# A change to a kernel

A Trainium2 kernel in Tile. Each change is traced through the code before it is run; then its result is given, and at the end why.

## The inputs

From the reference program:

~~~python
D_MODEL = 1024
BATCH = 1
SEQ = 1024
DEPTH = 1
CONV_WIDTH = D_MODEL // 2
RWKV_WIDTH = D_MODEL - CONV_WIDTH
RWKV_HEAD = 64
RWKV_HEADS = RWKV_WIDTH // RWKV_HEAD
CONV_K = 31
DECAY_LORA = 64
A_LORA = 64
GATE_LORA = 160
D_FF = 2816
FFN_CONV_K = 3
N_RWKV_IN = 3 * RWKV_WIDTH + DECAY_LORA + A_LORA + GATE_LORA
N_IN = 2 * CONV_WIDTH + N_RWKV_IN
RWKV_SPLITS = (RWKV_WIDTH, 2 * RWKV_WIDTH, 3 * RWKV_WIDTH,
               3 * RWKV_WIDTH + DECAY_LORA, 3 * RWKV_WIDTH + DECAY_LORA + A_LORA)
RMS_EPS = 1e-6
LN_EPS = 1e-5
LNX_EPS = 64e-5
kernel_name = 'hymba_conformer_rwkv7_convffn_adaln'
_drawn_inputs = setup_inputs
def setup_inputs(seed: int = 0) -> dict:
    key = jax.random.key(seed)
    ks = jax.random.split(key, 32)
    L = DEPTH
    nrm = lambda k, shape, s: jax.random.normal(k, shape, jnp.float32) * s
    return {
        'x': nrm(ks[0], (BATCH, SEQ, D_MODEL), 1.0),
        'c': nrm(ks[1], (BATCH, D_MODEL), 1.0),
        'ada_w': nrm(ks[2], (L, D_MODEL, 6 * D_MODEL), 0.5 * D_MODEL ** -0.5),
        'ada_b': nrm(ks[3], (L, 6 * D_MODEL), 0.02),
        'mix_pre_g': 1.0 + nrm(ks[4], (L, D_MODEL), 0.05),
        'mix_post_g': 1.0 + nrm(ks[5], (L, D_MODEL), 0.05),
        'w_in': nrm(ks[6], (L, D_MODEL, N_IN), D_MODEL ** -0.5),
        'conv_dw_w': nrm(ks[7], (L, CONV_K, CONV_WIDTH), CONV_K ** -0.5),
        'conv_dw_b': nrm(ks[8], (L, CONV_WIDTH), 0.02),
        'conv_ln_g': 1.0 + nrm(ks[9], (L, CONV_WIDTH), 0.05),
        'conv_ln_b': nrm(ks[10], (L, CONV_WIDTH), 0.02),
        'rwkv_mu': jax.random.uniform(ks[11], (L, N_RWKV_IN), jnp.float32),
        'w0': jax.random.uniform(ks[12], (L, RWKV_WIDTH), jnp.float32, minval=-5.0, maxval=1.0),
        'w2': nrm(ks[13], (L, DECAY_LORA, RWKV_WIDTH), 0.5 * DECAY_LORA ** -0.5),
        'a0': nrm(ks[14], (L, RWKV_WIDTH), 0.5),
        'a2': nrm(ks[15], (L, A_LORA, RWKV_WIDTH), 0.5 * A_LORA ** -0.5),
        'g2': nrm(ks[16], (L, GATE_LORA, RWKV_WIDTH), GATE_LORA ** -0.5),
        'k_k': 0.85 + nrm(ks[17], (L, RWKV_WIDTH), 0.05),
        'k_a': 1.0 + nrm(ks[18], (L, RWKV_WIDTH), 0.05),
        'r_k': nrm(ks[19], (L, RWKV_HEADS, RWKV_HEAD), 0.1),
        'lnx_g': 1.0 + nrm(ks[20], (L, RWKV_WIDTH), 0.05),
        'lnx_b': nrm(ks[21], (L, RWKV_WIDTH), 0.02),
        'w_out': nrm(ks[22], (L, D_MODEL, D_MODEL), D_MODEL ** -0.5),
        'ffn_pre_g': 1.0 + nrm(ks[23], (L, D_MODEL), 0.05),
        'ffn_post_g': 1.0 + nrm(ks[24], (L, D_MODEL), 0.05),
        'w_up': nrm(ks[25], (L, D_MODEL, 2 * D_FF), D_MODEL ** -0.5),
        'ffn_dw_w': nrm(ks[26], (L, FFN_CONV_K, 2 * D_FF), FFN_CONV_K ** -0.5),
        'ffn_dw_b': nrm(ks[27], (L, 2 * D_FF), 0.02),
        'w_down': nrm(ks[28], (L, D_FF, D_MODEL), D_FF ** -0.5),
    }
def setup_inputs(seed=0):
    import zlib
    import numpy as np
    out = dict(_drawn_inputs(seed))
    spreads = {}
    factors = {'mix_pre_g': 2.736,
     'mix_post_g': 3.394,
     'conv_dw_b': 7.297,
     'conv_ln_g': 15.844,
     'conv_ln_b': 38.348,
     'w2': 4.748,
     'k_k': 34.796,
     'k_a': 4.057,
     'lnx_g': 19.837,
     'lnx_b': 52.64,
     'ffn_pre_g': 2.963,
     'ffn_post_g': 4.189,
     'ffn_dw_b': 7.504}
    for name, (base, spread) in spreads.items():
        noise = np.random.default_rng([zlib.crc32(name.encode()), seed]).standard_normal(out[name].shape)
        drawn = base * np.exp(spread * noise) if base else spread * noise
        out[name] = __import__('jax').numpy.asarray(drawn.astype(out[name].dtype))
    for name, factor in factors.items():
        out[name] = (out[name] * factor).astype(out[name].dtype)
    return out
~~~

## The kernel

This version passes the check below. Parts that the changes do not touch are left out, as marked.

~~~python
import math
import numpy as np
import concourse.bass as bass
import concourse.tile as tile
from concourse import mybir
F32 = mybir.dt.float32
F32R = mybir.dt.float32r
AF = mybir.ActivationFunctionType
ALU = mybir.AluOpType
PSUM = bass.MemoryType.PSUM
DRAM = bass.MemoryType.DRAM
P = 128
D = 1024
T = 1024
HT = 512
NK = D // P
QT = HT // 2
CW = 512
NQ = 7
NFF = 2816
NU = NFF // P
NM = 2 * NU
KC = 31
DEC = math.exp(-0.5)
# ... lines 25 to 33 left out
NPV = _n
# ... lines 35 to 40 left out
NCC = _m
# ... lines 42 to 56 left out
def build(nc, tc, I, O):
    V, S, G, TE = nc.vector, nc.scalar, nc.gpsimd, nc.tensor
    cp = tc.alloc_tile_pool(name="const", bufs=1)
    wp = tc.alloc_tile_pool(name="w", bufs=3)
    dr = tc.alloc_tile_pool(name="dr", bufs=1, space=DRAM)
    hp = tc.alloc_tile_pool(name="hp", bufs=8)
    x0p = tc.alloc_tile_pool(name="x0p", bufs=1)
    def slot(pool, tag, name, n=HT, bufs=1, dt=F32):
        return pool.tile([P, n], dt, name=f"{tag}_{name}", tag=tag, bufs=bufs)
    x0 = [slot(x0p, "x", f"0_{k}", bufs=8) for k in range(NK)]
    pv = cp.tile([P, NPV], F32, name="pv")
    cst = cp.tile([P, NCC], F32, name="cst")
    w2a2 = cp.tile([P, 512], F32, name="w2a2")
# ... lines 70 to 77 left out
    def col(name, j=0, n=1):
        o = _cols[name] + j
        return pv[:, o:o + n]
    def cc(name, n):
        return cst[:, _cc[name]:_cc[name] + n]
# ... lines 83 to 85 left out
    ones, hind = cc("ones", 1), cc("hind", 2)
    EPS_RMS, EPS_LN, EPS_LNX = 1e-6, 1e-5, 64e-5
    small = cp.tile([P, 6], F32, name="small")
# ... lines 89 to 91 left out
    om = cp.tile([P, 15], F32, name="om")
    V.tensor_scalar(om, col("mu", 0, 15), -1.0, 1.0, ALU.mult, ALU.add)
    V.tensor_scalar(oka, col("k_a", 0, 4), -0.5, 1.0, ALU.mult, ALU.add)
    mod = cp.tile([P, 48], F32, name="mod")
    sc = cp.tile([P, 8], F32, name="sc")
    V.tensor_scalar(sc, col("c", 0, 8), 0.5, None, ALU.mult)
    th = mod[:, 0:8]
    S.activation(th, sc, AF.Tanh, bias=ZERO)
# ... lines 100 to 103 left out
    carry_q = cp.tile([P, 15], F32, name="carry_q")
    carry_z = cp.tile([P, NM, 2], F32, name="carry_z")
    ps_pool = tc.alloc_tile_pool(name="ps", bufs=1, space=PSUM)
    def bank(name, tag="s", bufs={"m": 2, "s": 1, "w": 2, "c": 1, "y": 1, "v": 1}):
        return ps_pool.tile([P, 512], F32, name=name, tag=tag, bufs=bufs[tag])
    def weight(src, name, n=512, pool=wp, bufs=3, e=G):
        w = slot(pool, "w", name, n, bufs)
        nc.sync.dma_start(w, src)
        hi = slot(pool, "wh", name, n, bufs, F32R)
        S.copy(hi, w)
        lo = slot(pool, "wl", name, n, bufs, F32R)
        e.tensor_tensor(lo, w, hi.bitcast(F32), ALU.subtract)
        return hi, lo
    spare, rate = iter(()), 1
    def project(ps, src, x, name, n=P, k0=0, k1=None, *args):
        K = len(x)
        for k0 in range(k0, k1 or K, 4):
            kn = min(4, K - k0)
            wh, wl = weight(src[:, k0 * n:(k0 + kn) * n], f"{name}_{k0}", kn * n, *args)
            for _ in range(rate):
                next(spare, None)
            for k in range(k0, k0 + kn):
                o = slice((k - k0) * n, (k - k0 + 1) * n)
                xh, xl = x[k]
                TE.matmul(ps, wh[:, o], xh, start=k == 0, stop=False)
                TE.matmul(ps, wh[:, o], xl, start=False, stop=False)
                TE.matmul(ps, wl[:, o], xh, start=False, stop=k == K - 1)
    def rstd(acc, name, rhs, nh, scale, epsv, guard=None, tag="x", b="m"):
        cps = bank(f"c_{name}", b)
        accs = acc if isinstance(acc, list) else [acc]
        n = 4 * nh * len(accs)
        for i in range(4 * len(accs)):
            TE.matmul(cps[:, i * nh:(i + 1) * nh], accs[i // 4][:, i % 4 * P:(i % 4 + 1) * P], rhs, start=True, stop=True)
        return rstd_of(cps, name, n, scale, epsv, guard, tag)
    def rstd_of(cps, name, n, scale, epsv, guard=None, tag="x"):
        r = cp.tile([P, n], F32, name=f"r_{name}", tag=f"rs{tag}", bufs=1 if n > 8 else 2)
        x = cp.tile([P, n], F32, name=f"rx_{name}", tag=f"rx{tag}", bufs=1)
        if guard is None:
            V.tensor_scalar(x, cps[:, :n], scale, epsv, ALU.mult, ALU.add)
        else:
            V.tensor_scalar(x, cps[:, :n], scale, guard * guard, ALU.mult, ALU.max)
        G.tensor_tensor(r, x, MHALF.broadcast_to([P, n]), ALU.pow)
        return r
    class Squares:
        def __init__(self, name, K, b):
            self.name, self.K, self.k, self.ps = name, K, 0, bank(f"c_{name}", b)
        def add(self, sq):
            for i in range(4):
                TE.matmul(self.ps[:, i:i + 1], sq[:, i * P:(i + 1) * P], ones, start=self.k == 0 and i == 0,
                          stop=self.k == self.K - 1 and i == 3, skip_group_check=True)
            self.k += 1
        def rstd(self):
            return rstd_of(self.ps, self.name, 4, 1.0 / D, EPS_RMS)
    def bcast(r, name, nh, rx=None, b="m"):
        rb = bank(f"rb_{name}", b)
        if nh > 1:
            rx = rx.rearrange("p (a j) -> p a j", a=4)
            S.copy(rx.rearrange("p a (h j) -> p (a h) j", h=nh), r.unsqueeze(2).broadcast_to([P, 4 * nh, P // nh]))
        for tt in range(4):
            lt = rx[:, tt] if nh > 1 else r[:, tt:tt + 1].broadcast_to([P, P])
            TE.matmul(rb[:, tt * P:(tt + 1) * P], lt, ident, start=True, stop=True)
        return rb
    def h_slot(name, dt=F32R):
        return slot(hp, "hl", name, HT, 9, dt)
    def modulate(x, g, b, name, e=None):
        hh = slot(hp, "hh", name, HT, 8, F32R)
        S.activation(x, x, AF.Identity, scale=g, bias=b)
        S.copy(hh, x)
        hl = h_slot(name)
        (e or G).tensor_tensor(hl, x, hh.bitcast(F32), ALU.subtract)
        return hh, hl
    def scaled(x, rb, g, b, name, vector):
        V.scalar_tensor_tensor(x, x, g, rb, ALU.mult, ALU.mult)
        hh, hl = slot(hp, "hh", name, HT, 8, F32R), None
        if vector:
            S.activation(hh, x, AF.Identity, bias=b)
            hl = h_slot(name)
            V.scalar_tensor_tensor(hl, x, b, hh.bitcast(F32), ALU.add, ALU.subtract)
        else:
            S.activation(x, x, AF.Identity, bias=b)
            S.copy(hh, x)
            hl = h_slot(name)
            G.tensor_tensor(hl, x, hh.bitcast(F32), ALU.subtract)
        return hh, hl
    def load_h(src, name):
        x = h_slot(f"x{name}", F32)
        nc.sync.dma_start(x, src)
        return x
    with first():
        sums = Squares("x0", 8, "m")
        for k in range(8):
            sq = slot(x0p, "sq", f"0{k}", bufs=3)
            S.activation(sq, x0[k], AF.Square, bias=ZERO)
            sums.add(sq)
        rb = bcast(sums.rstd(), "x0", 1)
    gm = mod[:, 8:16]
    def ada_cols(j, src, name, pool, tag, bufs, apool, atag, b="m", share=()):
        acc = slot(apool, atag, name, bufs=2 if share else 1)
        accs = [acc]
        for k in range(NK):
            w = slot(pool, tag, f"ad{name}_{k}", bufs=bufs)
            nc.sync.dma_start(w, src[k])
            if k % 8 in share:
                t = slot(apool, atag + "s", f"{name}_{k}", bufs=4)
                S.activation(t, w, AF.Identity, scale=sc[:, k:k + 1], bias=ZERO)
                if len(accs) == 1:
                    accs.append(t)
                else:
                    G.tensor_tensor(accs[1], accs[1], t, ALU.add)
            elif k == 0:
                V.tensor_scalar(acc, w, sc[:, 0:1], None, ALU.mult)
            else:
                V.scalar_tensor_tensor(acc, w, sc[:, k:k + 1], acc, ALU.mult, ALU.add)
            yield
        ps = bank(f"adr{name}", b)
        if share:
            V.tensor_tensor(acc, acc, accs[1], ALU.add)
        for m in range(4):
            TE.matmul(ps[:, m:m + 1], acc[:, m * P:(m + 1) * P], ones, start=True, stop=True)
        V.tensor_tensor(mod[:, j:j + 4], ps[:, 0:4], col("ada_b", j, 4), ALU.add)
    def ada_rest(groups, slab, ahead, last, b):
        todo = [(g, z, k) for g in groups for z in range(2) for k in range(NK)]
        tiles = {}
        def fetch(i):
            if i < len(todo):
                g, z, k = todo[i]
                tiles[i] = slab(i, f"adb{g}{z}_{k}")
                nc.sync.dma_start(tiles[i], I["ada2"][g, z, k])
        for i in range(ahead):
            fetch(i)
        for i, (g, z, k) in enumerate(todo):
            fetch(i + ahead)
            w, name = tiles.pop(i), f"b{g}{z}"
            if k == 0:
                acc = bank(f"ad{name}", b)
                V.tensor_scalar(acc, w, sc[:, 0:1], None, ALU.mult)
            else:
                o = last(name) if k == NK - 1 else acc
                V.scalar_tensor_tensor(o, w, sc[:, k:k + 1], acc, ALU.mult, ALU.add)
            if k == NK - 1:
                j = 16 + 8 * g + 4 * z
                ps = bank(f"adr{name}")
                for m in range(4):
                    TE.matmul(ps[:, m:m + 1], o[:, m * P:(m + 1) * P], ones, start=True, stop=True)
                V.tensor_tensor(mod[:, j:j + 4], ps[:, 0:4], col("ada_b", j, 4), ALU.add)
            yield
    h = [None] * NK
    started = {}
    def start(z):
        for part in (1, 0):
            j = part * 8 + 4 * z
            for _ in ada_cols(j, I["ada1"][part, z], f"a{part}{z}", x0p, "aw", 16, x0p, "aa", share=(2, 5)):
                pass
            if part == 1:
                V.scalar_tensor_tensor(gm[:, 4 * z:4 * z + 4], mod[:, j:j + 4], 1.0, col("mix_pre_g", 4 * z, 4), ALU.add, ALU.mult)
        for k in range(4 * z, 4 * z + 4):
            i = V.tensor_tensor(x0[k], x0[k], rb, ALU.mult)
            if z:
                tc.keep_in_program_order(i)
        for k in range(4 * z, 4 * z + 4):
            h[k] = modulate(x0[k], gm[:, k:k + 1], mod[:, k:k + 1], f"0_{k}", (V, G)[k % 2])
    with first():
        start(0)
    for i, (m, tag) in enumerate(zip((8, 10, 11, 12, 13, 14), "svwwcy")):
        started[m] = bank(f"p_first{m}", tag)
        project(started[m], I["w_in"][m], h, f"first{m}", P, 0, 4, x0p, 6, (G, V)[i % 2])
    nc.sync.dma_start(w2a2, I["w2a2"])
    with first():
        start(1)
    x0p.release()
    cv = tc.alloc_tile_pool(name="cv", bufs=1, side="right")
    rw = tc.alloc_tile_pool(name="rw", bufs=1, reuse_waits="tile")
    wk = tc.alloc_tile_pool(name="wk", bufs=1, reuse_waits="tile")
    tmp_pool = [rw]
    filler = [iter(())]
    def tmp(name, n=HT, dt=F32):
        return tmp_pool[0].tile([P, HT + 2], dt, name=f"q_{name}", tag="q", bufs=NQ)[:, :n]
    H0, H1 = slice(0, 64), slice(64, 128)
    HS = ((H0, 0), (H1, 1))
    mixed = [[dr.tile([P, HT], F32, name=f"mx{half}_{k}") for k in range(4)] for half in range(2)]
    mixed_r = [dr.tile([P, 4, HT], F32, name=f"mxr{half}") for half in range(2)]
    sd = [dr.tile([2, 4, 8, 64, 64], F32, name=f"sd{i}") for i in range(2)]
    def in_tile(h, m, name, n=P):
        k0 = 4 if m in started else 0
        ps = started.pop(m) if k0 else bank(f"p_{name}", "m")
        project(ps[:n], I["w_in"][m] if n == P else I["w_inl"], h, name, n, k0)
        return ps
    def shifted(ps, half, j, out, n=P):
        q = tmp(f"s{half}_{j}", HT + 1)
        if half == 0:
            G.memset(q[:n, 0:1], 0.0)
        else:
            G.tensor_copy(q[:n, 0:1], carry_q[:n, j:j + 1])
        S.activation(q[:n, 1:], ps[:n], AF.Identity, scale=col("mu", j)[:n], bias=ZERO[:n])
        outs = out if isinstance(out, list) else [out]
        w = HT // len(outs)
        for i, o in enumerate(outs):
            V.scalar_tensor_tensor(o, ps[:n, i * w:(i + 1) * w], om[:n, j:j + 1], q[:n, i * w:(i + 1) * w], ALU.mult, ALU.add)
        if half == 0:
            G.tensor_copy(carry_q[:n, j:j + 1], q[:n, HT:HT + 1])
        next(filler[0], None)
    ud = [[dr.tile([P, HT], F32, name=f"u{half}_{ct}") for ct in range(4)] for half in range(2)]
    def glu(h, half, ct):
        pg = in_tile(h, 2 * ct + 1, f"ug{half}_{ct}")
        sg = tmp(f"sg{half}_{ct}")
        S.activation(sg, pg, AF.Tanh, scale=0.5, bias=ZERO)
        pu = in_tile(h, 2 * ct, f"u{half}_{ct}")
        u = tmp(f"u{half}_{ct}")
        V.scalar_tensor_tensor(u, sg, 1.0, pu, ALU.add, ALU.mult)
        nc.sync.dma_start(ud[half][ct], u)
        next(filler[0], None)
    def conv(half, accs, taps):
        cw = lambda ct, k: col("conv_w", ct * KC + k)
        def load(ct):
            u = slot(cv, "cu3" if ct == 3 else "cu", f"{half}_{ct}", 30 + HT)
            if half == 0:
                G.memset(u[:, 0:30], 0.0)
            else:
                nc.sync.dma_start(u[:, 0:30], ud[0][ct][:, HT - 30:])
            nc.sync.dma_start(u[:, 30:], ud[half][ct])
            accs[ct] = slot(cv, f"cacc{ct}", f"{half}_{ct}")
            return u
        def vector():
            for ct in range(3):
                u, acc = load(ct), bank(f"cv{half}_{ct}", "v")
                yield V.tensor_scalar(acc, u[:, 0:HT], cw(ct, 0), col("conv_b", ct), ALU.mult, ALU.add)
                for k in range(1, KC):
                    o = accs[ct] if k == KC - 1 else acc
                    yield V.scalar_tensor_tensor(o, u[:, k:k + HT], cw(ct, k), acc, ALU.mult, ALU.add)
        def scalar():
            u, acc = load(3), accs[3]
            yield S.activation(acc, u[:, 0:HT], AF.Identity, scale=cw(3, 0), bias=col("conv_b", 3))
            for k in range(1, KC):
                t = slot(cv, "ctmp", f"{half}_{k}", bufs=2)
                i = S.activation(t, u[:, k:k + HT], AF.Identity, scale=cw(3, k), bias=ZERO)
                G.tensor_tensor(acc, acc, t, ALU.add)
                yield i
        v, s = vector(), scalar()
        n = 0
        while n < 3 * KC:
            for j in range(taps):
                i = next(v, None)
                if i is not None and j == 0:
                    tc.keep_in_program_order(i)
                if n % 3 == 0:
                    i = next(s, None)
                    if i is not None:
                        tc.keep_in_program_order(i)
                n += 1
            yield
    def conv_norm(accs, half, b):
        s = slot(cv, "cu", f"s{half}", 30 + HT)[:, :HT]
        V.tensor_tensor(s, accs[0], accs[1], ALU.add)
        V.tensor_tensor(s, s, accs[2], ALU.add)
        V.tensor_tensor(s, s, accs[3], ALU.add)
        mean = bank(f"cm{half}", b)
        TE.matmul(mean, nmean, s, start=True, stop=True)
        s2 = slot(cv, "cu3", f"s2{half}", 30 + HT)[:, :HT]
        for ct in range(4):
            V.tensor_tensor(accs[ct], accs[ct], mean, ALU.add)
            sq = s2 if ct == 0 else slot(cv, "ctmp", f"sq{half}_{ct}", bufs=2)
            S.activation(sq, accs[ct], AF.Square, bias=ZERO)
            if ct:
                G.tensor_tensor(s2, s2, sq, ALU.add)
        rb = bcast(rstd(s2, f"cv{half}", ones, 1, 1.0 / CW, EPS_LN, tag="c", b=b), f"cv{half}", 1, b=b)
        for ct in range(4):
            V.tensor_tensor(accs[ct], accs[ct], rb, ALU.mult)
            t = slot(cv, "ctmp", f"th{half}_{ct}", bufs=2)
            S.activation(t, accs[ct], AF.Tanh, scale=col("ln_g", ct), bias=col("ln_b", ct))
            S.activation(accs[ct], accs[ct], AF.Identity, scale=col("ln_g", ct), bias=col("ln_b", ct))
            V.scalar_tensor_tensor(accs[ct], t, 1.0, accs[ct], ALU.add, ALU.mult)
            nc.sync.dma_start(mixed[half][ct], accs[ct])
    def lora(h, half):
        la = rw.tile([P, HT], F32, name=f"la{half}", tag="la", bufs=2)
        shifted(in_tile(h, 8, f"la{half}"), half, 12, la)
        S.activation(la[:64], la[:64], AF.Tanh, bias=ZERO[:64])
        return la
    def split_in(x, hh, hl):
        S.copy(hh, x)
        V.tensor_tensor(hl, x, hh.bitcast(F32), ALU.subtract)
        return hh, hl
    def split3(t, x, low):
        S.copy(t, x)
        V.tensor_tensor(t[low], x[low], t[low].bitcast(F32), ALU.subtract)
    gated = [dr.tile([P, 4, HT], F32, name=f"gt{half}") for half in range(2)]
    bvd = [dr.tile([P, 4, QT], F32, name=f"bvd{q}") for q in range(4)]
    def gate_in(h, half):
        gd = tmp(f"gd{half}")
        shifted(in_tile(h, 9, f"gd{half}"), half, 13, gd)
        S.activation(gd, gd, AF.Tanh, scale=0.5, bias=ZERO)
        V.tensor_scalar(gd, gd, 0.5, 0.5, ALU.mult, ALU.add)
        gh, gl = split_in(gd, tmp(f"gh{half}", dt=F32R), tmp(f"gl{half}", dt=F32R))
        ge = tmp(f"ge{half}")[:96]
        shifted(in_tile(h, 0, f"ge{half}", 96), half, 14, ge, 96)
        S.activation(ge, ge, AF.Tanh, scale=0.5, bias=ZERO[:96])
        V.tensor_scalar(ge, ge, 0.5, 0.5, ALU.mult, ALU.add)
        e3 = tmp(f"e3{half}", dt=F32R)[:96]
        split3(e3, ge, slice(32, 64))
        return gh, gl, e3
    def gate_out(parts, half):
        gh, gl, e3 = parts
        wh, wl = weight(I["g2a"], f"g2{half}")
        g2b = slot(wp, "w", f"g2b{half}", bufs=3)[:96]
        nc.sync.dma_start(g2b, I["g2b"])
        w3 = slot(wp, "wh", f"g23{half}", HT, 3, F32R)[:96]
        split3(w3, g2b, slice(64, 96))
        for p in range(4):
            gb = bank(f"gt{half}{p}", "m")
            o = slice(p * P, (p + 1) * P)
            TE.matmul(gb, wh[:, o], gh, start=True, stop=False)
            TE.matmul(gb, wh[:, o], gl, start=False, stop=False)
            TE.matmul(gb, wl[:, o], gh, start=False, stop=False)
            TE.matmul(gb, w3[:, o], e3, start=False, stop=True)
            t = tmp(f"gt{half}_{p}")
            S.copy(t, gb)
            nc.sync.dma_start(gated[half][:, p], t)
    v3 = lambda t: t.rearrange("p (c t) -> p c t", c=8)
    flat = lambda t: t.rearrange("p i t -> p (i t)")
    bmask = lambda m, r, k: m[r].unsqueeze(1).broadcast_to([m[r].shape[0], k, 64])
    def shared_slot(tag, name):
        return slot(cv, tag, name).rearrange("p (i t) -> p i t", i=2)
    def v_tiles(half):
        new = lambda q, g: rw.tile([P, 2, QT], F32, name=f"v{2 * half + q}{g}", tag="v", bufs=5)
        t = {(q, g): new(q, g) for q, g in ((0, 0), (0, 1), (1, 0), (1, 1))}
        return [[t[q, g] for q in range(2)] for g in range(2)]
    def in_group(h, half, g, v):
        def new(x, q):
            if half == 0 and g == q == 1:
                return shared_slot({"k": "cacc1", "r": "cacc3"}[x], f"{x}{half}{g}")
            return rw.tile([P, 2, QT], F32, name=f"{x}{2 * half + q}{g}", tag=x, bufs=3)
        kvr = [[new("k", q) for q in range(2)], v, [new("r", q) for q in range(2)]]
        for i in range(2):
            p = 2 * g + i
            for x in range(3):
                shifted(in_tile(h, 10 + 3 * p + x, f"{'kvr'[x]}{half}{p}"), half, (4, 8, 0)[x] + p, [t[:, i] for t in kvr[x]])
        return kvr
    kvd = [[dr.tile([P, 2, 2, QT], F32, name=f"{x}d{g}") for x in "kvr"] for g in range(2)]
    def group_out(h, g):
        for i in range(2):
            p = 2 * g + i
            for x in range(3):
                t = tmp(f"{'kvr'[x]}1{p}")
                shifted(in_tile(h, 10 + 3 * p + x, f"{'kvr'[x]}1{p}"), 1, (4, 8, 0)[x] + p, t)
                nc.sync.dma_start(kvd[g][x][:, :, i], t.rearrange("p (q t) -> p q t", q=2))
    def group_back(q, g):
        kvr = []
        for x in range(3):
            t = rw.tile([P, 2, QT], F32, name=f"{'kvr'[x]}{q}{g}", tag="kvr"[x], bufs=(3, 5, 3)[x])
            nc.sync.dma_start(t, kvd[g][x][:, q % 2])
            kvr.append({q % 2: t})
        return kvr
    class Group:
        pass
    def prep(q, g, kvr, la, pcs, sa):
# ... lines 458 to 476 left out
        ep = rw.tile([P, 8, 65], F32, name=f"ep{n}", tag="ep", bufs=1)
# ... lines 478 to 480 left out
        S.activation(einv, cs, AF.Exp, scale=DEC / 2, bias=ZERO)
# ... lines 482 to 494 left out
        two = lambda name, sh: [wk.tile([P, 4] + sh, F32, name=f"{name}{x}{n}", tag=f"{name}{x}", bufs=3 + x) for x in range(2)]
        s.rkp, s.mq, s.bkt = rkp, mq, bkt = two("rkp", [3, 64]), two("mq", [2, 64]), two("bkt", [P])
        part = lambda t, x: t.rearrange("p (i x c t) -> p x i c t", i=2, x=2, c=2)[:, x]
        pic = lambda t: t.rearrange("p (i c) t -> p i c t", i=2)
        half = lambda t, x: t.rearrange("p (i x c) t -> p x i c t", i=2, x=2)[:, x]
        bk = wk.tile([P, 8, 2, 64], F32, name=f"bk{n}", tag="bk", bufs=2)
# ... lines 501 to 504 left out
        for r, hh in HS:
            V.tensor_tensor(bk[r, :, 1 - hh, :], v3(k)[r], v3(einv)[r], ALU.mult)
        V.scalar_tensor_tensor(a_, a_, 1.0, kkn, ALU.add, ALU.mult)
        for r, hh in HS:
# ... lines 509 to 511 left out
        ps = bank(f"bo{n}")
        TE.matmul(ps, bones, r_, start=True, stop=True)
# ... lines 514 to 516 left out
        s.at = at = wk.tile([P, 8, 64], F32, name=f"at{n}", tag="at", bufs=4)
# ... lines 518 to 527 left out
        for r, hh in HS:
# ... lines 529 to 538 left out
    def inverse(q, sa, sdg):
        ab = wk.tile([P, 272], F32, name=f"ab{q}", tag="rsb", bufs=1)
# ... lines 541 to 544 left out
        dp = wk.tile([P, 528], F32, name=f"dm{q}", tag="dm", bufs=1)
# ... lines 546 to 548 left out
        def blocks(t, n):
            v = t.rearrange("p (b x) -> p b x", x=17 * n)[:, :, 0:16 * n]
            return v.rearrange("p b (s t) -> p b s t", t=16)[:, :, :, 0:n]
# ... lines 552 to 559 left out
        for n in (4, 8):
# ... lines 561 to 563 left out
            for x in range(2):
                t = slot(rw, "t", f"dx{q}_{n}{x}", bufs=2)[:, :j * n ** 3].rearrange("p (j r c s) -> p j r c s", j=j, r=n, c=n)
                for i in range(j):
                    if x == 0:
                        u, v = a2[:, i, 0:n, n:2 * n].rearrange("p s r -> p r s"), d2[:, i, 0:n, 0:n]
                    else:
                        u, v = d2[:, i, n:2 * n, n:2 * n], y[:, i]
                    V.tensor_tensor(t[:, i], u.unsqueeze(2).broadcast_to([P, n, n, n]),
                                    v.rearrange("p s c -> p c s").unsqueeze(1).broadcast_to([P, n, n, n]), ALU.mult)
                if x == 0:
                    y = dp[:, 272:272 + j * n * n].rearrange("p (j r c) -> p j r c", j=j, r=n)
                o = d2[:, :, n:2 * n, 0:n] if x else y
                V.tensor_reduce(out=o, in_=t, op=ALU.add, axis=mybir.AxisListType.X)
        V.tensor_copy(dm[1].rearrange("p s t -> p t s"), dm[0])
# ... lines 578 to 581 left out
    def merge(gs, sdg):
        for s in gs:
            s.dd = dd = wk.tile([P, 2, 8, 64], F32, name=f"dd{s.n}", tag="bk", bufs=2)
            for x in range(2):
                for r, hh in HS:
                    nc.sync.dma_start(dd[r, x], sdg[x, 2 * s.g + hh].rearrange("c r t -> r c t"))
        for s in gs:
            pb = bank(f"pt{s.n}", "w").rearrange("p (c t) -> p c t", c=8)
            for c in range(8):
                for r, hh in HS:
                    TE.matmul(pb[r, c], s.at[r, c], s.dd[r, 0, c], start=True, stop=True)
            S.copy(s.dd[:, 0], pb)
        for st in range(3):
            for s in gs:
                hb = bank(f"hn{s.n}_{st}", "w").rearrange("p (c t) -> p c t", c=8)
                for c in range(8):
                    for r, hh in HS:
                        TE.matmul(hb[r, c], s.dd[r, 0, c], s.at[r, c] if st else s.dd[r, 1, c], start=True, stop=True)
                V.tensor_tensor(s.at, hb, s.dd[:, 1], ALU.add)
        for s in gs:
            s.wt = s.at
    def values(q, c, gs):
        uv = wk.tile([P, 4, 2, 64], F32, name=f"uv{q}_{c}", tag="uv", bufs=2)
        vb = bank(f"vb{q}_{c}", "w")[:, 0:256].rearrange("p (j i) -> p j i", j=4)
        for s in gs:
            for i in range(2):
                t = s.v[:, i * QT + c * 64:i * QT + (c + 1) * 64]
                TE.matmul(vb[H1, 2 * s.g + i], t[H0], cblk[H0, 0:64], start=True, stop=True)
                TE.matmul(vb[H0, 2 * s.g + i], t[H1], cblk[H1, 64:128], start=True, stop=True)
        for r, x in ((H1, 0), (H0, 1)):
            S.copy(uv[r, :, x, :], vb[r])
        return uv
    def chain(q, gs, pcs, zv, early=None):
        if zv is None:
            zv = wk.tile([P, 4, 2, 64], F32, name="zv0", tag="zv", bufs=2)
            for r, hh in HS:
                V.memset(zv[r, :, hh, :], 0.0)
        ys = rw.tile([P, 4, QT], F32, name=f"ys{q}", tag="ys", bufs=1)
        nx = values(q, 0, gs)
        for c in range(4):
            uv = nx
            for r, x in ((H1, 0), (H0, 1)):
                S.copy(zv[r, :, x, :], uv[r, :, x, :])
            last = q == 3 and c == 3
            if not last:
                zn = wk.tile([P, 4, 2, 64], F32, name=f"zv{q}_{c}", tag="zv", bufs=2)
                for r, hh in HS:
                    G.tensor_tensor(zn[r, :, hh, :], zv[r, :, hh, :], pcs[r, :, c].unsqueeze(2).broadcast_to([64, 4, 64]), ALU.mult)
            x = c // 2
            jobs = [(s, 2 * s.g + i, i * 4 + c, i * 2 + c % 2) for s in gs for i in range(2)]
            cb = bank(f"ch{q}_{c}", "c").rearrange("p (x i t) -> p x i t", x=2, i=4)
            yb = bank(f"y{q}_{c}", "y").rearrange("p (x i t) -> p x i t", x=2, i=4)
            rs = wk.tile([P, 272], F32, name=f"rs{q}_{c}", tag="rsb", bufs=1)[:, 0:256].rearrange("p (i t) -> p i t", i=4)
            for s, j, ci, d in jobs:
                for r, hh in HS:
                    TE.matmul(cb[r, 0, j], s.rkp[x][:, d, 1 + hh, :], zv[:, j, hh, :], start=True, stop=True)
            V.tensor_copy(rs[H0], cb[H0, 0])
            S.copy(rs[H1], cb[H1, 0])
            for s, j, ci, d in jobs:
                for r, hh in HS:
                    TE.matmul(cb[r, 1, j], s.wt[r, ci], rs[r, j], start=True, stop=True)
            if c < 3:
                nx = values(q, c + 1, gs)
            V.tensor_copy(uv[H0, :, 0, :], cb[H0, 1])
            S.copy(uv[H1, :, 1, :], cb[H1, 1])
            if not last:
                for s, j, ci, d in jobs:
                    for r, hh in HS:
                        TE.matmul(yb[r, 0, j], s.bkt[x][:, d, r], uv[:, j, hh, :], start=True, stop=True)
                for r, hh in HS:
                    V.tensor_tensor(zn[r, :, hh, :], yb[r, 0], zn[r, :, hh, :], ALU.add)
            for s, j, ci, d in jobs:
                for r, hh in HS:
                    TE.matmul(yb[r, 1, j], uv[:, j, hh, :], s.mq[x][:, d, hh, :], start=j == 0, stop=False, skip_group_check=True)
            for s, j, ci, d in jobs:
                for r, hh in HS:
                    TE.matmul(yb[r, 1, j], zv[r, j, hh, :], s.rkp[x][r, d, 0, :], start=False, stop=j == 3, skip_group_check=True)
            S.copy(ys[:, :, c * 64:(c + 1) * 64], yb[:, 1])
            if not last:
                zv = zn
            if c == 1 and early:
                early(ys)
        return ys, zv
    def finish(q, y, z):
        half, n = q // 2, f"{q}{z}"
        t0 = (q % 2) * QT + z * P
        part = slice(z * P, (z + 1) * P)
        p4 = lambda t: t.rearrange("p (i t) -> p i t", i=4)
        y = y[:, :, part]
        sq = slot(rw, "t", f"ysq{n}", bufs=2)
        S.activation(p4(sq), y, AF.Square, bias=ZERO)
        rb = bcast(rstd(sq, f"y{n}", hind, 2, 1.0 / 64, EPS_LNX, tag="y", b="s"), f"y{n}", 2, slot(rw, "t", f"yx{n}", bufs=2), "s")
        V.tensor_tensor(y, y, p4(rb), ALU.mult)
        bv = slot(rw, "t", f"bvl{n}", bufs=2)
        nc.sync.dma_start(p4(bv), bvd[q][:, :, part])
        gt = slot(rw, "t", f"gtl{n}", bufs=2)
        nc.sync.dma_start(p4(gt), gated[half][:, :, t0:t0 + P])
        for p in range(4):
            V.scalar_tensor_tensor(y[:, p], y[:, p], col("lnx_g", p), p4(bv)[:, p], ALU.mult, ALU.add)
            V.scalar_tensor_tensor(y[:, p], y[:, p], col("lnx_b", p), p4(gt)[:, p], ALU.add, ALU.mult)
        nc.sync.dma_start(mixed_r[half][:, :, t0:t0 + P], y)
    x1d = [[dr.tile([P, HT], F32, name=f"x1{half}_{k}") for k in range(8)] for half in range(2)]
    gpm, gf, gpf = mod[:, 16:24], mod[:, 32:40], mod[:, 40:48]
    def gains():
        V.tensor_tensor(gpm, mod[:, 16:24], col("mix_post_g", 0, 8), ALU.mult)
        V.scalar_tensor_tensor(gf, mod[:, 32:40], 1.0, col("ffn_pre_g", 0, 8), ALU.add, ALU.mult)
    def mix_in(half):
        xs = [load_h(mixed[half][k] if k < 4 else mixed_r[half][:, k - 4], f"o{half}{k}") for k in range(8)]
        return [split_in(x, slot(hp, "hh", f"o{half}{k}", HT, 8, F32R), h_slot(f"o{half}{k}")) for k, x in enumerate(xs)]
    def acts_in(j):
        x = slot(fa, "ax", f"{j}", bufs=3)
        nc.sync.dma_start(x, ad[j])
        return split_in(x, slot(fa, "ah", f"0_{j}", HT, NU, F32R), slot(fa, "al", f"0_{j}", HT, NU, F32R))
    md = [[dr.tile([P, HT], F32, name=f"md{half}_{m}") for m in range(8)] for half in range(2)]
    def square(sums, x):
        sq = tmp(f"sq{sums.name}{sums.k}")
        S.activation(sq, x, AF.Square, bias=ZERO)
        sums.add(sq)
    def x_rstd(half):
        acc = cp.tile([P, 8], F32, name=f"xacc{half}")
        for z in range(2):
            for tt in range(4):
                x = tmp(f"xs{half}_{z}{tt}")
                nc.sync.dma_start(x, I["xR"][tt, :, z])
                S.activation(x, x, AF.Square, bias=ZERO, accum_out=acc[:, 4 * z + tt:4 * z + tt + 1])
        x = cp.tile([P, 4], F32, name=f"rx_x{half}")
        r = cp.tile([P, 4], F32, name=f"r_x{half}")
        V.tensor_tensor(x, acc[:, 0:4], acc[:, 4:8], ALU.add)
        V.tensor_scalar(x, x, 1.0 / D, EPS_RMS, ALU.mult, ALU.add)
        G.tensor_tensor(r, x, MHALF.broadcast_to([P, 4]), ALU.pow)
        return r
    def out_proj(half, ins):
        sums = Squares(f"m{half}", 8, "v")
        for m in range(8):
            ps = bank(f"o{half}{m}", "m")
            project(ps, I["w_out"][m], ins, f"o{half}{m}")
            t = tmp(f"m{half}_{m}")
            S.copy(t, ps)
            nc.sync.dma_start(md[half][m], t)
            square(sums, t)
        return sums
    def channel_in(half, sums, b):
        rb = bcast(sums.rstd(), f"m{half}", 1, b=b)
        sums = Squares(f"f{half}", 8, "v")
        ts = [load_h(md[half][k], f"f{half}_{k}") for k in range(8)]
        xs = []
        for k in range(8):
            while len(xs) < min(k + 4, 8):
                xs.append(tmp(f"xr{half}_{len(xs)}"))
                nc.sync.dma_start(xs[-1], I["xT"][half, len(xs) - 1])
            t = ts[k]
            V.scalar_tensor_tensor(t, t, gpm[:, k:k + 1], rb, ALU.mult, ALU.mult)
            (V, G)[half == 0 and k % 2].tensor_tensor(t, t, xs[k], ALU.add)
            nc.sync.dma_start(x1d[half][k], t)
            square(sums, t)
        rb = bcast(sums.rstd(), f"f{half}", 1, b=b)
        return [scaled(t, rb, gf[:, k:k + 1], mod[:, 24 + k:25 + k], f"f{half}_{k}", k % 2 == 0) for k, t in enumerate(ts)]
    def up_tile(h, half, m):
        ps = bank(f"up{half}{m}", "m")
        project(ps, I["w_up"][m], h, f"up{half}{m}")
        a = tmp(f"za{half}_{m}")
        fw = lambda k: col("ffn_w", 3 * m + k)
        S.activation(a, ps, AF.Identity, scale=fw(2), bias=col("ffn_b", m))
        V.scalar_tensor_tensor(a[:, 2:], ps[:, 0:HT - 2], fw(0), a[:, 2:], ALU.mult, ALU.add)
        if half:
            G.tensor_tensor(a[:, 0:2], a[:, 0:2], carry_z[:, m], ALU.add)
        else:
            S.copy(carry_z[:, m], ps[:, HT - 2:])
        V.scalar_tensor_tensor(a[:, 1:], ps[:, 0:HT - 1], fw(1), a[:, 1:], ALU.mult, ALU.add)
        next(filler[0], None)
        return a
    def edges():
        fw = col("ffn_w", 0, 3 * NM).rearrange("p (m k) -> p m k", k=3)
        t = tmp("edge", NM)
        V.tensor_tensor(t, carry_z[:, :, 1], fw[:, :, 1], ALU.mult)
        for k in range(2):
            V.tensor_tensor(carry_z[:, :, k], carry_z[:, :, k], fw[:, :, 0], ALU.mult)
        V.tensor_tensor(carry_z[:, :, 0], carry_z[:, :, 0], t, ALU.add)
    ad = [dr.tile([P, HT], F32, name=f"act{j}") for j in range(NU)]
    def up(h, half, at=lambda j: None):
        acts = []
        for j in range(NU):
            at(j)
            g_ = up_tile(h, half, j)
            t = tmp(f"th{half}_{j}")
            S.activation(t, g_, AF.Tanh, bias=ZERO)
            V.scalar_tensor_tensor(g_, t, 1.0, g_, ALU.add, ALU.mult)
            v_ = up_tile(h, half, NU + j)
            V.tensor_tensor(g_, g_, v_, ALU.mult)
            if half == 0:
                nc.sync.dma_start(ad[j], g_)
            else:
                ah = slot(fa, "ah", f"{half}_{j}", HT, NU, F32R)
                al = slot(fa, "al", f"{half}_{j}", HT, NU, F32R)
                S.copy(ah, g_)
                V.tensor_tensor(al, g_, ah.bitcast(F32), ALU.subtract)
                acts.append((ah, al))
        return acts
    def down(acts, half):
        fs, xs = [], []
        acc = slot(mo, "xa", f"d{half}")
        for m in range(8):
            ps = bank(f"d{half}{m}", "m")
            project(ps, I["w_down"][m], acts, f"dn{half}{m}")
            t = slot(mo, "mo", f"f{half}_{m}", bufs=8)
            sq = acc if m == 0 else tmp(f"sqd{half}{m}")
            S.activation(sq, ps, AF.Square, bias=ZERO)
            V.tensor_scalar(t, ps, gpf[:, m:m + 1], None, ALU.mult)
            if m:
                V.tensor_tensor(acc, acc, sq, ALU.add)
            fs.append(t)
            xs.append(slot(fa, "x1", f"{half}_{m}", bufs=8))
            nc.sync.dma_start(xs[-1], x1d[half][m])
        rb = bcast(rstd(acc, f"d{half}", ones, 1, 1.0 / D, EPS_RMS, b="s"), f"d{half}", 1, b="s")
        rs = slot(fa, "rs", f"{half}")
        S.copy(rs, rb)
        for k in range(8):
            e = G if k % 3 == 2 else V
            e.tensor_tensor(fs[k], fs[k], rs if e is G else rb, ALU.mult)
            e.tensor_tensor(fs[k], fs[k], xs[k], ALU.add)
            nc.sync.dma_start(O["out"][half, k], fs[k])
    sas = [dr.tile([4, 8, 64, 64], F32, name=f"sa{i}") for i in range(2)]
    def unit(q, kvrs, la, before=None):
        pcs = wk.tile([P, 4, 4], F32, name=f"pc{q}", tag="pc", bufs=2)
        gs = [prep(q, g, kvrs[g], la, pcs, sas[q % 2]) for g in range(2)]
        inverse(q, sas[q % 2], sd[q % 2])
        if before:
            with first():
                before()
        merge(gs, sd[q % 2])
        return gs, pcs
    la = lora(h, 0)
    vt = v_tiles(0)
    kvrs = [in_group(h, 0, 0, vt[0])]
    ctags = ("ctmp", "cu", "ctmp", "cu3", "cacc0")
    spare = ada_rest(range(3), lambda i, n: slot(cv, ctags[i % 5], n, 30 + HT if ctags[i % 5][:2] == "cu" else HT,
                                                 2 if ctags[i % 5] == "ctmp" else 1)[:, :HT],
                     4, lambda n: slot(cv, "cacc2", n), "v")
    kvrs.append(in_group(h, 0, 1, vt[1]))
    zero = tmp("zero", HT)
    V.memset(zero, 0.0)
    for i in range(2):
        for j in range(2):
            for z in range(2):
                nc.sync.dma_start(sd[i][j, 2 * z:2 * z + 2].rearrange("h c r t -> (h c r t)").rearrange("(p f) -> p f", p=P), zero)
    rx1 = x_rstd(1)
    gates = gate_in(h, 0)
    with first():
        u0 = unit(0, kvrs, la)
        ys, zv = chain(0, *u0, None)
    rate = 2
    for ct in range(4):
        glu(h, 0, ct)
        if ct == 0:
            gate_out(gates, 0)
    with first():
        u1 = unit(1, kvrs, la, lambda ys=ys: [finish(0, ys, z) for z in range(2)])
        ys, zv = chain(1, *u1, zv, lambda ys: finish(1, ys, 0))
    xs = [load_h(I["xT"][1, k], f"1_{k}") for k in range(NK)]
    rb = bcast(rx1, "x1", 1)
    h = [scaled(x, rb, gm[:, k:k + 1], mod[:, k:k + 1], f"1_{k}", k % 2 == 0) for k, x in enumerate(xs)]
    for _ in spare:
        pass
    accs = [None] * 4
    rate = 1
    filler[0] = conv(0, accs, 8)
    la = lora(h, 1)
    for g in range(2):
        group_out(h, g)
    u2 = unit(2, [group_back(2, g) for g in range(2)], la, lambda ys=ys: finish(1, ys, 1))
    gates = gate_in(h, 1)
    for ct in range(4):
        glu(h, 1, ct)
        if ct == 0:
            gate_out(gates, 1)
    for _ in filler[0]:
        pass
    with first():
        conv_norm(accs, 0, "c")
    gains()
    with tc.high_priority(offset=500000):
        acc = out_proj(0, mix_in(0))
    with first():
        h = channel_in(0, acc, "m")
    ys, zv = chain(2, *u2, zv, lambda ys: finish(2, ys, 0))
    u3 = unit(3, [group_back(3, g) for g in range(2)], la, lambda ys=ys: finish(2, ys, 1))
    ys, zv = chain(3, *u3, zv, lambda ys: finish(3, ys, 0))
    finish(3, ys, 1)
    accs = [None] * 4
    filler[0] = conv(1, accs, 3)
    def between(j):
        nonlocal spare
        if j == 8:
            spare = ada_rest((3,), lambda i, n: slot(rw, "k", n, bufs=3), 2, lambda n: slot(cv, "cacc2", n), "c")
        if j == 18:
            conv_norm(accs, 1, "s")
    up(h, 0, between)
    V.tensor_tensor(gpf, mod[:, 40:48], col("ffn_post_g", 0, 8), ALU.mult)
    oin = mix_in(1)
    cv.release()
    wk.release()
    rw.release()
    mo = tc.alloc_tile_pool(name="mo", bufs=1, side="right", reuse_waits="tile")
    fa = tc.alloc_tile_pool(name="fa", bufs=1, reuse_waits="tile")
    tmp_pool[0] = fa
    acc = out_proj(1, oin)
    acts = [acts_in(j) for j in range(NU)]
    h = channel_in(1, acc, "s")
    edges()
    down(acts, 0)
    down(up(h, 1), 1)
    for pool in (fa, mo, ps_pool, hp, dr, wp, cp):
        pool.release()
def layout(inp):
# ... lines 896 to 899 left out
    mu = np.concatenate([vec(mu[:1664 + 128]), np.pad(np.tile(mu[1792:], 3), (0, 32)).reshape(P, 1)], 1)
# ... lines 901 to 920 left out
    ada1, ada2 = am[:2], am[2:]
    return {
        "pv": c(pv), "cst": constants(),
        "w2a2": c(np.concatenate([a["w2"][0], a["a2"][0]], 0)),
        "g2a": c(a["g2"][0][:128]), "g2b": np.tile(a["g2"][0][128:], (3, 1)),
# ... lines 926 to 930 left out
def kernel(**inputs):
    import concourse.bacc as bacc
    from concourse.bass_utils import run_bass_kernel_spmd
    arrays = layout(inputs)
    nc = bacc.Bacc("TRN2", target_bir_lowering=False, num_devices=1)
    I = {n: nc.dram_tensor(n, a.shape, mybir.dt.from_np(a.dtype), kind="ExternalInput").ap() for n, a in arrays.items()}
    O = {"out": nc.dram_tensor("out", (2, 8, P, HT), F32, kind="ExternalOutput").ap()}
    with tile.TileContext(nc, schedule_with_timeline_sim=True) as tc:
        build(nc, tc, I, O)
    r = run_bass_kernel_spmd(nc, [arrays], core_ids=[0])
    o = np.asarray(r.results[0]["out"])
    return np.ascontiguousarray(o.transpose(0, 3, 1, 2).reshape(1, T, D))
~~~

## The check

Each version is built for the chip and then run in the instruction-level simulator with its race detector on. The run must end, and the outputs must be finite and agree with the reference within bounds. A version can fail by a data race, a semaphore race, a deadlock, NaN or inf, wrong values, a read of memory that it has not written, or a refusal by the build. The simulator fills memory that was never written with NaN and refuses most reads of bytes that still belong to an earlier tile. Tile gives a tile its slot at its first write; tiles of one tag take their slots in the order in which the code first writes them, while other ready work may be reordered; a deadlock over slots is found when the kernel is built.

## Change 1, to the kernel above

~~~diff
--- before.py
+++ after.py
@@ -197,29 +197,30 @@
             sums.add(sq)
         rb = bcast(sums.rstd(), "x0", 1)
     gm = mod[:, 8:16]
-    def ada_cols(j, src, name, pool, tag, bufs, apool, atag, b="m", share=()):
-        acc = slot(apool, atag, name, bufs=2 if share else 1)
-        accs = [acc]
-        for k in range(NK):
-            w = slot(pool, tag, f"ad{name}_{k}", bufs=bufs)
+    def ada_cols(j, src, name, direct, share):
+        ps = bank(f"adr{name}")
+        accs = {}
+        for n, k in enumerate((*direct, *(k for k in range(NK) if k not in direct))):
+            w = slot(x0p, "aw", f"ad{name}_{k}", bufs=16)
             nc.sync.dma_start(w, src[k])
-            if k % 8 in share:
-                t = slot(apool, atag + "s", f"{name}_{k}", bufs=4)
+            if k in direct:
+                for m in range(4):
+                    TE.matmul(ps[:, m:m + 1], w[:, m * P:(m + 1) * P], sc[:, k:k + 1], start=n == m == 0, stop=False, skip_group_check=True)
+            elif k in share:
+                t = slot(x0p, "aas", f"{name}_{k}", bufs=4)
                 S.activation(t, w, AF.Identity, scale=sc[:, k:k + 1], bias=ZERO)
-                if len(accs) == 1:
-                    accs.append(t)
+                if S in accs:
+                    G.tensor_tensor(accs[S], accs[S], t, ALU.add)
                 else:
-                    G.tensor_tensor(accs[1], accs[1], t, ALU.add)
-            elif k == 0:
-                V.tensor_scalar(acc, w, sc[:, 0:1], None, ALU.mult)
+                    accs[S] = t
+            elif V not in accs:
+                accs[V] = slot(x0p, "aa", name)
+                V.tensor_scalar(accs[V], w, sc[:, k:k + 1], None, ALU.mult)
             else:
-                V.scalar_tensor_tensor(acc, w, sc[:, k:k + 1], acc, ALU.mult, ALU.add)
-            yield
-        ps = bank(f"adr{name}", b)
-        if share:
-            V.tensor_tensor(acc, acc, accs[1], ALU.add)
-        for m in range(4):
-            TE.matmul(ps[:, m:m + 1], acc[:, m * P:(m + 1) * P], ones, start=True, stop=True)
+                V.scalar_tensor_tensor(accs[V], w, sc[:, k:k + 1], accs[V], ALU.mult, ALU.add)
+        for e, acc in accs.items():
+            for m in range(4):
+                TE.matmul(ps[:, m:m + 1], acc[:, m * P:(m + 1) * P], ones, start=False, stop=e is V and m == 3, skip_group_check=True)
         V.tensor_tensor(mod[:, j:j + 4], ps[:, 0:4], col("ada_b", j, 4), ALU.add)
     def ada_rest(groups, slab, ahead, last, b):
         todo = [(g, z, k) for g in groups for z in range(2) for k in range(NK)]
@@ -252,8 +253,7 @@
     def start(z):
         for part in (1, 0):
             j = part * 8 + 4 * z
-            for _ in ada_cols(j, I["ada1"][part, z], f"a{part}{z}", x0p, "aw", 16, x0p, "aa", share=(2, 5)):
-                pass
+            ada_cols(j, I["ada1"][part, z], f"a{part}{z}", (0, 1, 2), (3,))
             if part == 1:
                 V.scalar_tensor_tensor(gm[:, 4 * z:4 * z + 4], mod[:, j:j + 4], 1.0, col("mix_pre_g", 4 * z, 4), ALU.add, ALU.mult)
         for k in range(4 * z, 4 * z + 4):
~~~

### Trace

1. The diff, in order.
   - `ada_cols` is now a plain function with arguments `direct, share`; it was a generator with pool, tag and bank arguments.
   - Its PSUM tile is `bank(f"adr{name}")`, taken without a tag, at the top. It was `bank(f"adr{name}", b)` with `b="m"`, at the end.
   - The slab order is now `direct`, then the rest. `w` is tag "aw" in `x0p` with 16 buffers, as before.
   - Direct slabs feed TE, four matmuls each, into columns 0..3 of `ps`.
   - `accs` is a dict keyed by engine. Tag "aas" keeps 4 buffers; tag "aa" has 1 buffer and had 2.
   - The add of the two accumulators is gone; eight final matmuls replace four.
   - `start` calls `ada_cols(..., (0, 1, 2), (3,))` without the draining loop.

2. Loop order for one call. `(*direct, *(k for k in range(NK) if k not in direct))` gives 0,1,2,3,4,5,6,7, with n equal to k. Slabs 0, 1 and 2 go to TE. Slab 3 goes to S and becomes `accs[S]`, and no second shared slab exists, so the G add never runs. Slab 4 creates `accs[V]`, and 5, 6 and 7 accumulate into it. All eight are covered once, each with its own `sc[:, k:k + 1]`.

3. Are the direct matmuls right in value and legal? `w[:, m * P:(m + 1) * P]` is a [128,128] stationary F32 operand and `sc[:, k:k + 1]` is a [128,1] moving F32 operand. The output, `ps[:, m:m + 1]`, sums over partitions w[p, col]·sc[p, k]. That is the product the V path forms before multiplying by `ones`. `sc` is written by `V.tensor_scalar(sc, col("c", 0, 8), 0.5, ...)` well before, and `w` by its DMA. Both operands lie in SBUF and the output in PSUM. Values agree.

4. Does accumulation survive four columns sharing a bank? `start=n == m == 0` is true only for n=0, m=0. The Trainium skill's PSUM page says such a matmul clears the bits of the whole 2 KiB bank on the quadrants written, and that a later matmul without the flag overwrites where the bit is clear and adds where it is set.
   - n=0, m=1..3: bits clear, so they overwrite.
   - n=1 and n=2, all m: bits set, so they add.
   - Final pass: `accs` iterates S then V by insertion, so columns 0..3 get S's sum, then V's. `stop` falls on V with m=3, which is the very last matmul.
   Matmuls complete in program order on TE, so the order holds. The reader `V.tensor_tensor(mod[:, j:j + 4], ps[:, 0:4], ...)` depends on all of them. The group is sound.

5. Slots in SBUF. "aa" now has one buffer: the part-0 accumulator waits until the part-1 accumulator's four matmuls have read it. Those matmuls need only that call's own slabs and `ps`. "aas" receives one tile per call across 4 buffers, and space shrinks. Nothing in SBUF itself makes a cycle.

6. Which PSUM bank does `ps` now occupy? `def bank(name, tag="s", bufs={"m": 2, "s": 1, ...})` makes the default "s", with one buffer. The call used to pass "m", with two. Tiles of tag "s" in code order up to the first use after `start(1)`:
   - `start(0)`: adra10, then adra00.
   - `zip((8, 10, 11, 12, 13, 14), "svwwcy")`: the first pair is m=8 with tag "s", so `started[8] = bank("p_first8", "s")`.
   - `start(1)`: adra11, then adra01.
   Does each occupant leave before the next needs the slot?

7. First hand-overs. adra10 is written by slab 0's matmul and last read by the `mod` add for j=8. It is then free for adra00, whose last reader is the add for j=0. p_first8 follows. Its matmuls need `h[0..3]`, which `start(0)` has produced. Up to here everything proceeds.

8. The hand-over p_first8 to adra11. `project(started[m], I["w_in"][m], h, f"first{m}", P, 0, 4, ...)` covers k=0..3 only. With K = `len(h)` = 8, `stop=k == K - 1` is never true there, and nothing reads the bank yet. `started[8]` is kept until `lora` calls `in_tile(h, 8, ...)`, where `k0 = 4 if m in started else 0` continues with k=4..7 into the same tile. Only then does `shifted` read it, by `S.activation(q[:n, 1:], ps[:n], ...)` and the V operation. So p_first8 holds the only "s" slot until matmuls with `h[4]..h[7]` have run.

9. Who produces `h[4]..h[7]`? `start(1)` does, by `modulate(x0[k], gm[:, k:k + 1], mod[:, k:k + 1], ...)` for k=4..7. These read `gm[:, 4:8]` and `mod[:, 4:8]`. `mod[:, 12:16]`, from which `gm[:, 4:8]` is made, comes from adra11; `mod[:, 4:8]` comes from adra01. Both banks are tag "s". The first write to adra11 is the matmul of slab 0, and it needs the slot p_first8 holds.

10. The cycle in one line: adra11 waits for p_first8 to be released; p_first8 is released after `shifted` for m=8; that waits for the k=4..7 matmuls; those wait for `h[4..7]`; those wait for adra11 and adra01.

11. Could scheduling break it? `start(1)` stands under `with first():`, which may raise its priority. If adra11 were written ahead of p_first8, the slot could circulate. But tiles of one tag are first written in the order the code writes them, and p_first8's first write, in `project` with k=0, stands before `start(1)`. The order adra00, p_first8, adra11 is therefore fixed, and priority cannot swap it. A second buffer would be another exit, but `bufs[tag]` for "s" is 1. The old "m" bank had two buffers: `rb` from `bcast(sums.rstd(), "x0", 1)` kept one and adr used the other, and none of the `started` tiles carries "m".

12. Remaining places. `rb` in "m" stays live through `start(1)` as before, with its other buffer now idle there. `S in accs` needs the engine objects to serve as dict keys; `S` and `V` are each bound once, so identity would match. The left-out lines (constants, layout, part of `prep`) do not bear on the order of the tag through `start(1)`. `ada_rest` takes `bank(f"adr{name}")` in "s" too, but only after the point of the cycle.

13. Weighing. The arithmetic and the PSUM accumulation hold. The single fault is the slot cycle on tag "s", met on every schedule at the second call of `start`, before any value is compared. Because it concerns slots, it should appear when the kernel is built, as a deadlock. The forecast is a deadlock.

Verdict before the run: it deadlocks (chance of passing: 3 in 100).

### Result

The version deadlocked.

~~~text
DeadlockException: Deadlock detected!
Tile ctmp_adb00_5_852 (needed by I-853, InstDMACopy from kernel.py::232) is waiting for a slot of tag 'ctmp' of pool 'cv' (bufs=2); all of that tag's slots are held by ctmp_adb00_0_822, ctmp_adb00_2_826.
Tile cu_adb00_6_880 (needed by I-881, InstDMACopy from kernel.py::232) is waiting for a slot of tag 'cu' of pool 'cv' (bufs=1); all of that tag's slots are held by cu_adb00_1_824.
Tile cu3_adb01_0_929 (needed by I-930, InstDMACopy from kernel.py::232) is waiting for a slot of tag 'cu3' of pool 'cv' (bufs=1); all of that tag's slots are held by cu3_adb00_3_828.
Tile cacc0_adb01_1_950 (needed by I-951, InstDMACopy from kernel.py::232) is waiting for a slot of tag 'cacc0' of pool 'cv' (bufs=1); all of that tag's slots are held by cacc0_adb00_4_830.
Tile w_r01_0_769 (needed by I-770, InstDMACopy from kernel.py::111) is waiting for a slot of tag 'w' of pool 'w' (bufs=3); all of that tag's slots are held by w_k01_4_720, w_r00_4_696, w_v01_4_744.
Tile wh_r00_4_698 (needed by I-699, InstTensorCopy from kernel.py::113) is waiting for a slot of tag 'wh' of pool 'w' (bufs=3); all of that tag's slots are held by wh_k00_4_650, wh_la0_4_618, wh_v00_4_674.
Tile aa_a01_473 (needed by I-474, InstTensorScalarPtr from kernel.py::218) is waiting for a slot of tag 'aa' of pool 'x0p' (bufs=1); all of that tag's slots are held by aa_a11_427.
Tile adra11_402 (needed by I-405, InstMatmult from kernel.py::208) is waiting for a slot of tag 's' of pool 'ps' (bufs=1); all of that tag's slots are held by p_first8_287.
Tile adb00_832 (needed by I-833, InstTensorScalarPtr from kernel.py::240) is waiting for a slot of tag 'v' of pool 'ps' (bufs=1); all of that tag's slots are held by p_first10_306.
If the tiles on a line above must be live at the same time, raise bufs= for their tag or give some of them another tag.
  line 938, in kernel: with tile.TileContext(nc, schedule_with_timeline_sim=True) as tc:
~~~

## Trying a fix

Steps 6 to 10 found it: the message's adra11_402 waits for tag 's' (bufs=1), held by p_first8_287, and the other waits queue behind. The accumulator bank needs a slot that no started tile holds; tag "m", which it had before, has two buffers and supplies it.

~~~diff
--- before.py
+++ after.py
@@ -199,5 +199,5 @@
     gm = mod[:, 8:16]
     def ada_cols(j, src, name, direct, share):
-        ps = bank(f"adr{name}")
+        ps = bank(f"adr{name}", "m")
         accs = {}
         for n, k in enumerate((*direct, *(k for k in range(NK) if k not in direct))):
~~~

The bank of `rb` keeps one "m" slot through `start(1)`; the four adr banks pass the other along, each freed by its `mod` add. No started tile has tag "m", so `h[4]` to `h[7]` can be made and p_first8 can leave. The PSUM total is unchanged. The single "aa" buffer also circulates. What remains is a fault in the new matmul group that the deadlock hid, which seems unlikely. Chance of passing: 92 in 100.

The patched version passed the check.

The run confirms that the four adr tiles circulate in "m" beside `rb`, that one "aa" buffer is enough, and that the new matmul group gives values within bounds; it was not run on a chip. The patch cures the fault: it restores the old bank tag and keeps the direct matmuls and the split accumulators. It gives up only the use of tag "s" for these tiles; the printed code shows no other place to mend.

## Why change 1 failed

Two rules of the check decide the case: Tile gives a tile its slot at its first write, and tiles of one tag are first written in code order. So a tile left open on a one-buffer tag must not need anything that a later tile of that tag produces.

Before the change `b="m"` kept `ada_cols` off "s". `ada_rest` still writes `bank(f"adr{name}")` in "s", but it fills `mod` only from column 16 on, which `h[4]..h[7]` do not read, so no cycle forms there.

On a chip. The build stops while the instructions are being ordered, so no program exists and nothing reaches a chip.

The trace in hindsight. Steps 6 and 8 to 11 decide the case and hold. Step 5 rightly found that the single "aa" buffer makes no cycle of its own: its wait in the message ends once the bank is free, as the patched version shows. The deadlock left step 4's accumulation and step 12's dict keys without a numerical check; the patched version passed it with both in place.

To carry over. When a change to a helper drops or alters the tag of a tile, list in code order all tiles of the tag it then falls into. If the tiles held open there can fill all of its buffers, check that at least one of them can be released without what the new tile produces.
